# A change to a kernel

A Trainium2 kernel in raw Bass. Each change is traced through the code before it is run; then its result is given, and at the end why.

## The inputs

From the reference program:

~~~python
D_MODEL = 1024
BATCH = 1
SEQ = 512
DEPTH = 2
N_EVEN = (DEPTH + 1) // 2
N_ODD = DEPTH // 2
MLA_HEADS = 8
MLA_Q_RANK = 384
MLA_KV_RANK = 256
MLA_NOPE = 64
MLA_ROPE = 32
MLA_V = 64
MLA_QK = MLA_NOPE + MLA_ROPE
Q_BLOCK = 128
RET_HEADS = 8
RET_DK = 64
RET_DV = 64
RET_CHUNK = 128
RET_DECAY_BASE = 5.0
GLA_HEADS = 4
GLA_DK = 128
GLA_DV = 256
GLA_GATE_RANK = 16
GLA_TAU = 16.0
GLA_CHUNK = 64
D_FF = 2816
CONV_W = 3
ROPE_THETA = 10000.0
EPS = 1e-6
EVEN_SPLIT = (MLA_Q_RANK, MLA_KV_RANK, MLA_ROPE,
              RET_HEADS * RET_DK, RET_HEADS * RET_DK, RET_HEADS * RET_DV, RET_HEADS * RET_DV)
EVEN_IN = MLA_Q_RANK + MLA_KV_RANK + MLA_ROPE + 2 * RET_HEADS * RET_DK + 2 * RET_HEADS * RET_DV
EVEN_OUT = MLA_HEADS * MLA_V + RET_HEADS * RET_DV
ODD_SPLIT = (GLA_HEADS * GLA_DK, GLA_HEADS * GLA_DK, GLA_HEADS * GLA_DV, GLA_HEADS * GLA_DV,
             GLA_GATE_RANK, GLA_GATE_RANK)
ODD_OUT = GLA_HEADS * GLA_DV
D_MIX = D_MODEL
FOX_HEADS = 8
N_GROUPS = 4
def setup_inputs(seed=0):
    out = dict(first_inputs(seed))
    for name, value in second_inputs(seed + 1).items():
        if name != "x":
            out[name + "_2"] = value
    return out
def setup_inputs(seed=0):
    import zlib
    import numpy as np
    out = dict(_drawn_inputs(seed))
    spreads = {}
    factors = {'mla_q_norm': 8.0,
     'mla_kv_norm': 8.0,
     'mla_q_head_norm': 8.0,
     'mla_k_head_norm': 8.0,
     'ret_out_norm': 13.175,
     'gla_b_gate_fwd': 2.996,
     'gla_b_gate_bwd': 3.142,
     'gla_out_norm': 12.255,
     'ffn_conv_b': 2.75,
     's5_a_re_2': 64.0,
     's5_a_im_2': 31.928,
     's5_log_dt_2': 36.304,
     's5_b_re_2': 45.888,
     's5_b_im_2': 49.872,
     's5_c_re_2': 48.296,
     's5_c_im_2': 51.496,
     's5_b_glu_2': 200.0,
     'mlstm_conv_b_2': 48.455,
     'mlstm_i_bias_2': 64.0,
     'moe_b_group_2': 27.109,
     'moe_b_expert_2': 27.149,
     'ffn_norm': 4.205}
    for name, (base, spread) in spreads.items():
        noise = np.random.default_rng([zlib.crc32(name.encode()), seed]).standard_normal(out[name].shape)
        drawn = base * np.exp(spread * noise) if base else spread * noise
        out[name] = jnp.asarray(drawn.astype(out[name].dtype))
    for name, factor in factors.items():
        out[name] = (out[name] * factor).astype(out[name].dtype)
    return out
~~~

## The kernel

This version passes the check below. Parts that the changes do not touch are left out, as marked.

~~~python
from contextlib import ExitStack
import numpy as np
import concourse.bass as bass
from concourse import mybir
ALU = mybir.AluOpType
ACT = mybir.ActivationFunctionType
F32 = mybir.dt.float32
F16 = mybir.dt.float16
U32 = mybir.dt.uint32
I32 = mybir.dt.int32
AX = mybir.AxisListType.X
MUL, ADD, SUB, MAX, MIN = ALU.mult, ALU.add, ALU.subtract, ALU.max, ALU.min
S = 512
D = 1024
KT = 8
FF = 22
SLOT = 4096
NT = 50
MAGIC = 12582912.0
# ... lines 20 to 52 left out
WEIGHTS = (
# ... lines 54 to 58 left out
PER = {name: min(4, SLOT // (kt * 128)) for name, _, kt in WEIGHTS}
PER["w_odd_qk"] = 3
CHUNKS = [(name, t, min(t + PER[name], nt), kt) for name, nt, kt in WEIGHTS for t in range(0, nt, PER[name])]
# ... lines 62 to 64 left out
def place(name, t):
    return FIRST[name] + t // PER[name], t % PER[name]
class Sig:
    def __init__(self, sem):
        self.sem, self.n, self.at = sem, 0, {}
    def up(self, *event):
        self.n += 1
        self.at[event] = self.n
        return self.sem, 1
# ... lines 74 to 77 left out
    def mark(self, *event):
        self.at[event] = self.n
    def past(self, *event):
        return self.sem, self.at[event]
    def now(self):
        return self.sem, self.n
class Count(Sig):
    def past(self, *event):
        return self.sem, 0
# ... lines 87 to 94 left out
    def wait_ge(self, sem, value):
        if self.seen.get(id(sem), 0) < value:
            self.seen[id(sem)] = value
            self.e.wait_ge(sem, value)
class Parts:
    def __init__(self, hi, lo, inv, sig, tag, inv_at):
        self.hi, self.lo, self.inv, self.sig, self.tag, self.inv_at = hi, lo, inv, sig, tag, inv_at
    def ready(self, c):
        return self.sig.past("lo", self.tag, c)
class Kernel:
# ... lines 105 to 108 left out
        self.T = self.sb("T", [128, NT, S])
# ... lines 110 to 115 left out
        self.small = self.sb("small", [128, 320])
        self.sc = self.sb("sc", [128, 96])
        self.PB = [ctx.enter_context(nc.psum_tensor(f"PB{i}", [128, S], F32)) for i in range(8)]
# ... lines 119 to 122 left out
        self.as_hi = [self.AS[:, i, :] for i in range(KT)]
        self.as_lo = [self.AS[:, KT + i, :] for i in range(KT)]
# ... lines 125 to 128 left out
    def s(self, name):
        if name not in self.sigs:
            if name not in self.sems:
                self.sems[name] = self.ctx.enter_context(self.nc.semaphore(name))
            self.sigs[name] = self.kind(self.sems[name])
        return self.sigs[name]
# ... lines 135 to 137 left out
        for name, sig in old.items():
            self.s(name).at.update(sig.at)
    def t(self, i, p0=0, p1=128):
        return self.T[p0:p1, i, :]
# ... lines 142 to 144 left out
    def cst(self, name, p=128, a=0, n=None):
        c, w = CST[name]
        n = w if n is None else n
        return self.csts[0:p, c + a:c + a + n]
    def flat(self, t0, t1, n, p=128):
        return self.T[0:p, t0:t1, :].rearrange("p a b -> p (a b)")[:, 0:n]
    def quarters(self, i):
        _, t0, t1, kt = CHUNKS[i]
        n, j = (t1 - t0) * kt * 32, i % 2
        raw = [self.raw[:, j, n * q:n * q + n] for q in range(4)]
        hi = [self.WS[:, j, 0, n * q:n * q + n] for q in range(4)]
        lo = [self.WS[:, j, 1, n * q:n * q + n] for q in range(4)]
        return n, raw, hi, lo
    def split_cols(self, i):
        c = 16 * (i % 2)
        return (self.sc[:, c + a:c + b] for a, b in ((0, 4), (4, 8), (8, 9), (9, 10), (10, 11), (11, 12)))
    def weights(self, i):
        _, t0, t1, kt = CHUNKS[i]
        return [self.WS[:, i % 2, h, 0:(t1 - t0) * kt * 128].rearrange("p (t k c) -> p t k c", t=t1 - t0, k=kt)
                for h in range(2)]
    def tile_scale(self, i):
        return self.sc[:, 32 + i % 4:33 + i % 4]
# ... lines 167 to 169 left out
    def given_parts(self, stage, tag):
        sig = self.s(f"dve_{stage}")
        return Parts(self.as_hi, self.as_lo, self.sc[:, 41:42], sig, tag, sig.past("inv", tag))
# ... lines 173 to 180 left out
def act_square(k, e, w, i, q):
    n, raw, _, _ = k.quarters(i)
# ... lines 183 to 196 left out
def scale_of(e, w, sig, total, log2n, s, inv, tmp, *event):
    ti, si = tmp.bitcast(I32), s.bitcast(I32)
    e.tensor_scalar(ti, total.bitcast(I32), 23, None, ALU.logical_shift_right).then_inc(*sig.up("exponent", *event))
    w.wait_ge(*sig.now())
    e.tensor_scalar(ti, ti, -0.5, 130 + 63.5 + log2n / 2, MUL, ADD).then_inc(*sig.up("half", *event))
    w.wait_ge(*sig.now())
    e.tensor_scalar(si, ti, 23, None, ALU.logical_shift_left).then_inc(*sig.up("s", *event))
    w.wait_ge(*sig.now())
    e.reciprocal(inv, s).then_inc(*sig.up(*event))
def dve_scale(k, e, w, i):
    if i >= len(CHUNKS):
        return
    _, ar, tot, s, inv, tmp = k.split_cols(i)
    sig = k.s("dve_split")
    w.wait_ge(*k.s("pool_split").past("sum", i))
    e.tensor_reduce(tot, ar, AX, ADD).then_inc(*sig.up("total", i))
    w.wait_ge(*sig.now())
    scale_of(e, w, sig, tot, 19, s, inv, tmp, "scale", i)
def act_hi_quarter(k, e, w, i, q):
    _, raw, hi, _ = k.quarters(i)
    _, _, _, s, _, _ = k.split_cols(i)
    w.wait_ge(*k.s("dve_split").past("scale", i))
    if i >= 2:
        w.wait_ge(*k.s("pe_tile").past("chunk", i - 2))
    e.activation(hi[q], raw[q], ACT.Identity, scale=s).then_inc(*k.s("act_split").up("hi", i, q))
# ... lines 222 to 225 left out
def dve_lo_quarter(k, e, w, i, q):
    _, raw, hi, lo = k.quarters(i)
    _, _, _, s, _, _ = k.split_cols(i)
    w.wait_ge(*k.s("act_split").past("hi", i, q))
    e.scalar_tensor_tensor(lo[q], raw[q], s, hi[q], MUL, SUB).then_inc(*k.s("dve_split").up("lo", i, q))
# ... lines 231 to 241 left out
def pool_ahead(k, e, w, name, tiles):
    for t in tiles:
        i, q = place(name, t)
        if q == 0:
            pool_sum(k, e, w, i + 1)
def dve_ahead(k, e, w, name, t, act):
    i, q = place(name, t)
    if q == 0:
        _, _, _, _, inv, _ = k.split_cols(i)
        w.wait_ge(*act.inv_at)
        w.wait_ge(*k.s("dve_split").past("scale", i))
        e.tensor_tensor(k.tile_scale(i), inv, act.inv, MUL).then_inc(*k.s("dve_split").up("sc", i))
# ... lines 254 to 261 left out
def pe_tile(k, e, w, name, t, act, bank, first):
    i, q = place(name, t)
    kt = CHUNKS[i][3]
    wh, wl = k.weights(i)
    sig = k.s("pe_tile")
    w.wait_ge(*k.s("dve_split").past("lo", i, 3))
    for c in range(kt):
        if first:
            w.wait_ge(*act.ready(c))
        e.matmul(bank, wh[:, q, c, :], act.hi[c], start=c == 0, stop=False)
        e.matmul(bank, wh[:, q, c, :], act.lo[c], start=False, stop=False)
        m = e.matmul(bank, wl[:, q, c, :], act.hi[c], start=False, stop=c == kt - 1)
    m.then_inc(*sig.up(name, t))
    if q == CHUNKS[i][2] - CHUNKS[i][1] - 1:
        sig.mark("chunk", i)
def pe_rows(k, e, w, name, t0, q, act, bank, first):
    i, _ = place(name, t0)
    wh, wl = k.weights(i)
    sig = k.s("pe_tile")
# ... lines 281 to 292 left out
def act_evac(k, e, w, name, t, q=None):
    i, _ = place(name, t)
    w.wait_ge(*k.s("pe_tile").past(name, t, *(() if q is None else (q,))))
# ... lines 296 to 298 left out
    e.activation(out, src, ACT.Ln, scale=1.0 / n, bias=eps).then_inc(*sig.up("ln", *event))
    w.wait_ge(*sig.now())
    e.activation(out, out, ACT.Exp, scale=-0.5).then_inc(*sig.up(*event))
def act_root(e, x, n, eps, sig, *event):
    e.activation(x, x, ACT.Sqrt, scale=1.0 / n, bias=eps).then_inc(*sig.up("root", *event))
def act_square_sum(k, e, w, i, a, *event):
    w.wait_ge(*k.s("act_junk").now())
    e.activation(k.junk[:, 0:S], a, ACT.Square, accum_out=k.small[:, 256 + i:257 + i]).then_inc(*k.s("act_junk").up(*event))
# ... lines 307 to 319 left out
    which = NORM_GAIN[stage]
# ... lines 321 to 325 left out
def act_norm(k, e, w, stage, tmp):
    v, a = k.s(f"dve_{stage}"), k.s(f"act_{stage}")
    which = NORM_GAIN[stage]
    w.wait_ge(*k.s("dve_setup").past("gain"))
    for i in range(KT):
        w.wait_ge(*v.past("h", "norm", i))
        e.activation(k.as_hi[i], tmp[i % 2], ACT.Identity, scale=k.sc[:, 64 + which:65 + which]).then_inc(
            *a.up("hi", "norm", i))
def dve_scale_from(k, e, w, stage, tag, n, log2n, last):
    v, g = k.s(f"dve_{stage}"), k.s(f"pool_{stage}")
    sm = k.small
    w.wait_ge(*last)
    e.tensor_reduce(sm[:, 288:289], sm[:, 256:256 + n], AX, ADD).then_inc(*v.up("sum", tag))
    w.wait_ge(*g.past("total", tag))
    scale_of(e, w, v, sm[:, 289:290], log2n, k.sc[:, 40:41], k.sc[:, 41:42], sm[:, 290:291], "inv", tag)
def pool_total(k, e, w, stage, tag):
    v, g = k.s(f"dve_{stage}"), k.s(f"pool_{stage}")
    w.wait_ge(*v.past("sum", tag))
    e.partition_all_reduce(k.small[:, 289:290], k.small[:, 288:289], 128, bass.bass_isa.ReduceOp.add).then_inc(
        *g.up("total", tag))
def act_parts(k, e, w, stage, tag, tiles, hi):
    v, a = k.s(f"dve_{stage}"), k.s(f"act_{stage}")
    w.wait_ge(*v.past("inv", tag))
    for i, src in enumerate(tiles):
        e.activation(hi[i], src, ACT.Identity, scale=k.sc[:, 40:41]).then_inc(*a.up("hi", tag, i))
def dve_parts(k, e, w, stage, tag, tiles, hi, lo):
    v, a = k.s(f"dve_{stage}"), k.s(f"act_{stage}")
    w.wait_ge(*v.past("inv", tag))
    for i, src in enumerate(tiles):
# ... lines 355 to 361 stand in the diff
            w.wait_ge(*a.past("square", i))
            src = k.t(36 + i % 2)
        else:
            w.wait_ge(*v.past("out", i))
            src = k.x[i]
        e.matmul(k.PB[3][:, :], k.cst("ones"), src, start=i == 0, stop=i == KT - 1).then_inc(*p.up("total", i))
    for t in range(8):
        if t >= 4:
# ... lines 370 to 376 stand in the diff
        total(7)
def act_out(k, e, w, stage, name, then):
    v, a, p = k.s(f"dve_{stage}"), k.s(f"act_{stage}"), k.s(f"pe_{stage}")
    for t in range(8):
        act_ahead(k, e, w, name, t)
        if then == "rms":
            w.wait_ge(*v.past("out", t))
            if t >= 2:
                w.wait_ge(*p.past("total", t - 2))
            e.activation(k.t(36 + t % 2), k.x[t], ACT.Square).then_inc(*a.up("square", t))
        elif then == "sum":
            w.wait_ge(*v.past("out", t))
            act_square_sum(k, e, w, t, k.x[t], stage, "xsum", t)
def dve_out(k, e, w, stage, name, act):
    v = k.s(f"dve_{stage}")
    for t in range(8):
        dve_ahead(k, e, w, name, t, act)
        sc = act_evac(k, e, w, name, t)
        e.scalar_tensor_tensor(k.x[t], k.PB[OUT_BANKS[t % 4]][:, :], sc, k.x[t], MUL, ADD).then_inc(*v.up("out", t))
# ... lines 396 to 398 left out
    e.activation(t1, t1, ACT.Exp, scale=-1.0).then_inc(*sig.up("exp", *event))
# ... lines 400 to 444 left out
def even0_tiles(k):
    class At:
        rq, rk, rv, rg = ([k.t(i) for i in range(a, a + 4)] for a in (0, 4, 8, 12))
        cq, kro, ckv = [k.t(i) for i in (16, 17, 18)], k.t(19), [k.t(20), k.t(21)]
        tmp = [k.t(i) for i in range(22, 30)]
# ... lines 450 to 466 left out
        rows = [k.flat(22 + 2 * j, 24 + 2 * j, 768) for j in range(4)]
        kT, v, qT = [k.t(i) for i in range(8)], [k.t(8 + i) for i in range(4)], [k.t(34 + i) for i in range(8)]
        prob = [[k.wide8[:, 3 * u + i, :] for i in range(3)] for u in range(2)]
# ... lines 470 to 482 left out
def even0_pe(k, e, w):
    m, p, a, v, g = even0_tiles(k), k.s("pe_even0"), k.s("act_even0"), k.s("dve_even0"), k.s("pool_even0")
    PB = k.PB
# ... lines 486 to 667 left out
    def free(bank):
# ... lines 669 to 672 left out
def even0_act(k, e, w):
    m, p, a, v, g = even0_tiles(k), k.s("pe_even0"), k.s("act_even0"), k.s("dve_even0"), k.s("pool_even0")
    PB, H = k.PB, k.h
# ... lines 676 to 688 left out
        sc = act_evac(k, e, w, "w_in_even", t)
# ... lines 690 to 692 left out
        sc = act_evac(k, e, w, "w_in_even", 4, q)
# ... lines 694 to 703 left out
        e.activation(cos, cos, ACT.Sin, scale=-1.0, bias=k.col("halfpi")).then_inc(*a.up("cos", what))
# ... lines 705 to 707 left out
        sc = act_evac(k, e, w, "w_in_even", t)
# ... lines 709 to 715 left out
        sc = act_evac(k, e, w, "w_in_even", t)
# ... lines 717 to 741 left out
            w.wait_ge(*k.s("pe_tile").past("w_in_even", 21))
# ... lines 743 to 770 left out
    def prob(n, u):
        w.wait_ge(*v.past("top", n, u))
        if n >= 3:
            w.wait_ge(*p.past("turn", n - 3, u))
        if n >= 2:
            w.wait_ge(*v.past("diag", n - 2, u))
        e.activation(m.prob[u][n % 3], PB[MLA_SCORE[n % 2][u]][:, :], ACT.Exp, scale=-1.0, bias=m.low[u][n % 2],
                     accum_out=m.den[u][n % 2]).then_inc(*a.up("prob", n, u))
# ... lines 779 to 840 left out
    e.tensor_scalar(tmp, sin, 1.0 / TWO_PI, MAGIC, MUL, ADD).then_inc(*v.up("turns", what, 1))
    w.wait_ge(*v.now())
    e.tensor_scalar(tmp, tmp, MAGIC, None, SUB).then_inc(*v.up("turns", what, 2))
# ... lines 844 to 847 left out
    e.tensor_scalar(sin, sin, PI_IN, -PI_IN, MIN, MAX).then_inc(*v.up("angle", what))
def even0_dve(k, e, w):
    m, p, a, v, g = even0_tiles(k), k.s("pe_even0"), k.s("act_even0"), k.s("dve_even0"), k.s("pool_even0")
    PB, H = k.PB, k.h
# ... lines 852 to 882 left out
    for out, name, scale, rest in ((m.qcol, "qhn", -MLA_SCALE, -MLA_SCALE), (m.kcol, "khn", 1.0, 1.0)):
# ... lines 884 to 1011 left out
        e.tensor_copy(m.probT[1][n % 2], PB[1][:, :]).then_inc(*v.up("turn", n))
# ... lines 1013 to 1049 left out
    w.wait_ge(*k.s("pe_tile").past("w_in_even", 21))
# ... lines 1051 to 1059 left out
        stage, before = f"ffn{layer}", ("even0", "odd0")[layer]
        up, down = f"w_up{layer}", f"w_down{layer}"
        tmp = [k.t(36 + i) for i in range(3)]
# ... lines 1063 to 1065 left out
        hi = [k.t(i).bitcast(F16)[:, 0:S] for i in range(FF)]
        lo = [k.t(i).bitcast(F16)[:, S:2 * S] for i in range(FF)]
        then = "sum" if layer else "rms"
    sig = k.s(f"dve_{At.stage}")
    At.parts = Parts(At.hi, At.lo, k.sc[:, 41:42], sig, "hid", sig.past("inv", "hid"))
# ... lines 1071 to 1074 left out
    z5 = s5_at(k)
# ... lines 1076 to 1099 left out
    z5 = s5_at(k)
# ... lines 1101 to 1105 left out
        e.activation(z5.cs, z5.cs, ACT.Sin, scale=-1.0, bias=k.col("halfpi")).then_inc(*a.up("s5_cos"))
# ... lines 1107 to 1109 left out
        e.activation(z5.out[1][0], z5.out[1][0], ACT.Copy, scale=-1.0).then_inc(*a.up("s5_c"))
# ... lines 1111 to 1115 left out
    z5 = s5_at(k)
# ... lines 1117 to 1167 left out
        e.tensor_tensor(z5.f4, z5.f4, z5.kk, SUB).then_inc(*v.up("s5_f4"))
# ... lines 1169 to 1242 left out
    z5 = s5_at(k)
# ... lines 1244 to 1278 left out
        z5 = s5_at(k)
# ... lines 1280 to 1310 left out
        e.activation(m.hi[i], m.hid[i], ACT.Identity, scale=k.sc[:, 40:41]).then_inc(*a.up("hi", "hid", i))
# ... lines 1312 to 1317 left out
        z5 = s5_at(k)
# ... lines 1319 to 1349 left out
        tmp = [k.t(36 + i) for i in range(3)]
# ... lines 1351 to 1361 left out
        chunk = [k.t(37), k.t(38)]
        on = k.wide[:, 2048:3072]
# ... lines 1364 to 1374 left out
    back = 1 if h < 2 else 2
# ... lines 1376 to 1378 left out
    return k.PB[b[0 if q in (1, 2) else 1]][:, 256 * (q // 2):256 * (q // 2) + 256]
# ... lines 1380 to 1397 left out
def odd0_pe(k, e, w):
    m, p, a, v, g = odd0_at(k), k.s("pe_odd0"), k.s("act_odd0"), k.s("dve_odd0"), k.s("pool_odd0")
    PB = k.PB
# ... lines 1401 to 1487 left out
    def back(h):
        w.wait_ge(*a.past("on", h, 3))
        for i in range(2):
            for q in range(4):
                o = 256 * q + 128 * i
                x = e.transpose(gla_back(k, h, i)[:, 128 * q:128 * q + 128], m.on[:, o:o + 128], k.cst("ident"))
            x.then_inc(*p.up("back", h, i))
# ... lines 1495 to 1505 left out
    def free(bank):
        w.wait_ge(*v.past("head", 3, 1))
    pe_out(k, e, w, "odd0", "w_out_odd", k.given_parts("odd0", "mix"), "rms", free)
def odd0_act(k, e, w):
    m, p, a, v, g = odd0_at(k), k.s("pe_odd0"), k.s("act_odd0"), k.s("dve_odd0"), k.s("pool_odd0")
    PB, H = k.PB, k.h
# ... lines 1512 to 1514 left out
    def gate(h, s, d):
        z, _, tb = gate_banks(h, s)
# ... lines 1517 to 1535 left out
                w.wait_ge(*k.s("pe_tile").past("w_odd_v", 15))
# ... lines 1537 to 1549 left out
        sc = act_evac(k, e, w, "w_odd_qk", t)
# ... lines 1551 to 1562 left out
        sc = act_evac(k, e, w, "w_odd_v", t)
# ... lines 1564 to 1599 left out
def odd0_dve(k, e, w):
    m, p, a, v, g = odd0_at(k), k.s("pe_odd0"), k.s("act_odd0"), k.s("dve_odd0"), k.s("pool_odd0")
    PB, H = k.PB, k.h
    act = k.normed_parts("odd0", 2)
    dve_norm(k, e, w, "odd0", "mix_odd", m.tmp)
    def gate(h, s, d):
        z, ab, _ = gate_banks(h, s)
# ... lines 1607 to 1617 left out
            e.tensor_tensor(bb, bb, ax, SUB).then_inc(*v.up("gate", h, d))
# ... lines 1619 to 1668 left out
                    w.wait_ge(*k.s("pe_tile").past("w_odd_v", 15))
                    e.tensor_copy(new, ps).then_inc(*v.up("S", h, n, d))
# ... lines 1671 to 1675 left out
                    e.scalar_tensor_tensor(new, old, m.dec[h][d][:, c:c + 1], ps, MUL, ADD).then_inc(*v.up("S", h, n, d))
# ... lines 1677 to 1684 left out
def odd0_pool(k, e, w):
# ... lines 1686 to 1695 left out
    def gate(h, s, d):
# ... lines 1697 to 1710 left out
                w.wait_ge(*k.s("pe_tile").past("w_odd_v", 15))
# ... lines 1712 to 1731 left out
    m, stage = moe_at(k, layer), MIXER[layer]
# ... lines 1733 to 1751 left out
    stage = MIXER[layer]
# ... lines 1753 to 1763 left out
    m, stage = moe_at(k, layer), MIXER[layer]
# ... lines 1765 to 1775 left out
    e.tensor_tensor(m.parts, k.PB[7][:, :], k.t(38), MUL).then_inc(*v.up("parts"))
    for i in range(4):
        e.tensor_tensor(k.x[i], k.x[i], k.t(38), MUL).then_inc(*v.up("ln_scale", i))
def pool_layernorm(k, e, w, layer, *done):
    m, stage = moe_at(k, layer), MIXER[layer]
# ... lines 1781 to 1803 left out
    e.tensor_tensor(m.gwr[:, :, 0:20], m.wr, k.col("lng", 8 * row, n=8).unsqueeze(2).to_broadcast([128, 8, 20]), MUL).then_inc(
        *g.up("gain_route"))
    w.wait_ge(*a.past("ln_rstd"))
    w.wait_ge(*p.past("parts"))
    for i in range(4, KT):
        e.tensor_tensor(k.x[i], k.x[i], k.t(38), MUL).then_inc(*g.up("ln_scale", i))
def even1_at(k):
    class At:
        fq, fk = [k.t(i) for i in range(4)], [k.t(4 + i) for i in range(4)]
        vv = [k.t(8 + i) for i in range(4)]
        u = [k.t(i) for i in range(16, 20)]
        cum, c, t2, one = (k.t(i, 0, 8) for i in (20, 26, 27, 41))
        wf = k.flat(38, 39, 64).rearrange("p (k e) -> p k e", k=8)
        qsc = k.sc[:, 42:43]
        qT, kT = [k.t(24), k.t(25)], [k.t(26), k.t(27)]
        prob, probT = [k.wide8[:, i, :] for i in (2, 3, 6, 7)], [k.t(12), k.t(13)]
        rows = [k.t(i) for i in (23, 41, 38, 40)]
        low, den, inv = ([k.small[:, a + 4 * i:a + 4 * i + 4] for i in range(2)] for a in (224, 248, 312))
# ... lines 1822 to 1827 stand in the diff
        mag, r, kk, cs, sn, f4, mag4 = (k.small[:, 16 * i:16 * i + 16] for i in range(1, 8))
        dt = k.small[:, 224:240]
        lam = {1: (k.small[:, 128:144], k.small[:, 144:160]), 2: (k.small[:, 160:176], k.small[:, 176:192]),
               3: (k.small[:, 192:208], k.small[:, 208:224]), 4: (dt, mag)}
        t1, t2, nre, den = kk, cs, sn, r
        zr, zi = k.small[:, 240:256], k.small[:, 296:312]
# ... lines 1834 to 1840 left out
        turn = [(k.t(21), k.t(22)), (k.t(28), k.t(33)), (k.t(12), k.t(13)), (k.t(23), k.t(40))]
        scr = k.t(14), k.t(15)
        w = [[k.t(42 + q) for q in range(4)], [k.t(46 + q) for q in range(4)]]
    return At
FOX_SCORE, FOX_TURN, FOX_OUT, FOX_BACK = (0, 1, 3), (2, 6), (4, 5), 7
# ... lines 1846 to 1852 stand in the diff
    n = 4 * h + i - 3
# ... lines 1854 to 1868 stand in the diff
            w.wait_ge(*p.past("score", h - 2, 3))
        e.dma_start(m.qT[j][0:64, :], m.fq[h // 2][r, :]).then_inc(*k.s(f"in_head{j}").dma(h, "q"))
        e.dma_start(m.kT[j][0:64, :], m.fk[h // 2][r, :]).then_inc(*k.s(f"in_head{j}").dma(h, "k"))
        e.dma_start(m.kT[j][64:65, :], m.cum[h:h + 1, :]).then_inc(*k.s(f"in_head{j}").dma(h))
# ... lines 1873 to 1878 stand in the diff
def even1_pe(k, e, w):
    m, z5 = even1_at(k), s5_at(k)
    p, a, v, g = k.s("pe_even1"), k.s("act_even1"), k.s("dve_even1"), k.s("pool_even1")
    PB = k.PB
    act = k.given_parts("even1", "x")
    for t in range(4):
        if t == 2:
            w.wait_ge(*k.s("in_fox_f").past("w"))
            for c in range(KT):
                x = e.matmul(PB[3][0:8, :], m.wf[:, c, :], k.x[c], start=c == 0, stop=c == KT - 1)
# ... lines 1889 to 1891 left out
        pe_tile(k, e, w, "w_in_even_2", t, act, PB[t][:, :], t == 0)
    def drive(z):
# ... lines 1894 to 1896 left out
        else:
            w.wait_ge(*k.s("dve_ffn1").past("out", 7))
            w.wait_ge(*a.past("evac", 3))
        for c in range(4):
            for s in range(4):
                for q in range(4):
                    rows = slice(32 * q, 32 * q + 32)
# ... lines 1904 to 1909 left out
        pe_tile(k, e, w, "w_in_even_2", t, act, PB[t % 4][:, :], False)
# ... lines 1911 to 1946 left out
    def back(t):
        w.wait_ge(*v.past("divide", 2 * t + 1))
        w.wait_ge(*(a.past("back", t - 1) if t else v.past("y", 3)))
        for i in range(4):
            x = e.transpose(PB[FOX_BACK][:, 128 * i:128 * i + 128], m.rows[i][:, 128 * t:128 * t + 128], k.cst("ident"))
        x.then_inc(*p.up("back", t))
    def observe(c):
        w.wait_ge(*v.past(*(("y", c - 1) if c else ("s5_x", 1, 3))))
        for j in range(4):
            for q in range(4):
                rows = slice(32 * q, 32 * q + 32)
                o = 128 * c + 32 * j
                e.matmul(PB[7][rows, 128 * j:S], z5.kern[rows, o:o + 32], m.u[c][rows, 0:S - 128 * j], start=j == 0, stop=False,
                         skip_group_check=True)
        for t in range(4):
            for z in range(2):
                for q in range(4):
                    rows, st = slice(32 * q, 32 * q + 32), 32 * (4 * c + q)
                    w.wait_ge(*v.past("s5_state", q))
# ... lines 1966 to 1982 stand in the diff
            turn(h, i)
            if h == 7:
                gate(i)
# ... lines 1986 to 2003 stand in the diff
    p, a, v, g = k.s("pe_even1"), k.s("act_even1"), k.s("dve_even1"), k.s("pool_even1")
    PB = k.PB
    act_parts(k, e, w, "even1", "x", k.x, k.as_hi)
# ... lines 2007 to 2013 stand in the diff
        e.activation(si, si, ACT.Sin, scale=6.283184).then_inc(*a.up("sines", q))
    def s5_x(z):
        for q in (0, 2):
            w.wait_ge(*p.past("s5_x", z))
            e.activation(z5.w[z][q], PB[4 + q][:, :], ACT.Copy).then_inc(*a.up("s5_x", z, q))
    e.preload_act_table_set(SIN_SILU)
    for t in range(4):
        act_ahead(k, e, w, "w_in_even_2", t)
        sc = act_evac(k, e, w, "w_in_even_2", t)
        e.activation(m.u[t].rearrange("p (s c) -> p c s", s=4), PB[t][:, :].rearrange("p (c s) -> p c s", s=4),
                     ACT.Identity, scale=sc).then_inc(*a.up("evac", t))
# ... lines 2025 to 2027 left out
    act_log_sigmoid(k, e, w, a, m.c, m.cum, "fox_ln")
    s5_x(0)
    for t in range(4, 8):
        act_ahead(k, e, w, "w_in_even_2", t)
        act_evac(k, e, w, "w_in_even_2", t)
        w.wait_ge(*v.past("q_scale"))
        e.activation(m.fq[t - 4], PB[t % 4][:, :], ACT.Identity, scale=m.qsc).then_inc(*a.up("evac", t))
        if t == 4:
            s5_x(1)
    for t in range(8, 12):
        act_ahead(k, e, w, "w_in_even_2", t)
        sc = act_evac(k, e, w, "w_in_even_2", t)
        e.activation(m.fk[t - 8], PB[t % 4][:, :], ACT.Identity, scale=sc).then_inc(*a.up("evac", t))
    for q in range(4):
# ... lines 2042 to 2047 stand in the diff
        if h:
            w.wait_ge(*p.past("turn", h - 1, i))
        if h >= 2 and i == 0:
            w.wait_ge(*v.past("inv", h - 2))
        e.activation(m.prob[i][:, 0:n], PB[fox_score_bank(h, i)][:, 0:n], ACT.Exp, scale=-1.0,
                     bias=m.low[h % 2][:, i:i + 1], accum_out=m.den[h % 2][:, i:i + 1]).then_inc(*a.up("prob", h, i))
    def turn(h, i):
# ... lines 2055 to 2060 left out
        e.activation(m.probT[i % 2][:, 0:n], PB[FOX_TURN[i % 2]][:, 0:n], ACT.Copy).then_inc(*a.up("turn", h, i))
    def back(t):
        w.wait_ge(*p.past("back", t))
        e.activation(m.mix[t], PB[FOX_BACK][:, :], ACT.Copy).then_inc(*a.up("back", t))
    def gelu(i):
        w.wait_ge(*v.past("y", i))
# ... lines 2067 to 2081 stand in the diff
                act_hi_quarter(k, e, w, out, i)
        if h == 4:
            for i in range(4):
# ... lines 2085 to 2113 stand in the diff
    m, z5 = even1_at(k), s5_at(k)
    p, a, v, g = k.s("pe_even1"), k.s("act_even1"), k.s("dve_even1"), k.s("pool_even1")
    PB = k.PB
    act = k.given_parts("even1", "x")
    dve_scale_from(k, e, w, "even1", "x", 8, 19, k.s("act_junk").past("ffn1", "xsum", 7))
    dve_parts(k, e, w, "even1", "x", k.x, k.as_hi, k.as_lo)
# ... lines 2120 to 2123 left out
    def rotate(q, what, back):
        (co, si), (x, y) = z5.turn[q], z5.scr
        ur, ui = z5.w[0][q], z5.w[1][q]
        w.wait_ge(*v.now())
        e.tensor_tensor(x, ur, si, MUL).then_inc(*v.up(what, q, 0))
        e.tensor_tensor(y, ui, si, MUL).then_inc(*v.up(what, q, 1))
        w.wait_ge(*v.past(what, q, 0))
        e.tensor_tensor(ur, ur, co, MUL).then_inc(*v.up(what, q, 2))
        w.wait_ge(*v.past(what, q, 1))
        e.tensor_tensor(ui, ui, co, MUL).then_inc(*v.up(what, q, 3))
        w.wait_ge(*v.past(what, q, 2))
        e.tensor_tensor(ur, ur, y, SUB if back else ADD).then_inc(*v.up(what, q, 4))
        w.wait_ge(*v.past(what, q, 3))
        e.tensor_tensor(ui, ui, x, ADD if back else SUB).then_inc(*v.up(what, q))
# ... lines 2138 to 2141 left out
    def states(q):
        w.wait_ge(*v.past("state_in", q))
        for z in range(2):
            x = z5.w[z][q]
            for c in range(4):
                cc, st = slice(128 * c, 128 * c + 128), 4 * c + q
# ... lines 2148 to 2155 stand in the diff
            w.wait_ge(*v.now())
            e.tensor_scalar(m.t2, m.c, 0.0, None, MIN).then_inc(*v.up("fox_min"))
    s5_x(0)
    dve_ahead(k, e, w, "w_in_even_2", 4, act)
    i = place("w_in_even_2", 4)[0]
    w.wait_ge(*k.s("dve_split").past("sc", i))
    e.tensor_scalar(m.qsc, k.tile_scale(i), -0.125, None, MUL).then_inc(*v.up("q_scale"))
    w.wait_ge(*v.past("fox_min"))
    w.wait_ge(*a.past("fox_ln"))
    e.tensor_tensor(m.c, m.t2, m.cum, SUB).then_inc(*v.up("fox_gate"))
    w.wait_ge(*v.now())
    w.wait_ge(*g.past("one"))
    e.tensor_tensor_scan(m.cum, m.one, m.c, 0.0, MUL, ADD).then_inc(*v.up("cum"))
# ... lines 2169 to 2175 left out
    def top(h, i):
        n = 128 * i + 128
        w.wait_ge(*p.past("score", h, i))
        if h >= 2 and i == 0:
            w.wait_ge(*a.past("prob", h - 2, 3))
        e.tensor_reduce(m.low[h % 2][:, i:i + 1], PB[fox_score_bank(h, i)][:, 0:n], AX, MIN).then_inc(*v.up("top", h, i))
    def seen(c):
        w.wait_ge(*p.past("observe", c))
        e.scalar_tensor_tensor(m.ys[c].rearrange("p (c s) -> p s c", s=4), m.u[c].rearrange("p (s c) -> p s c", s=4),
                               k.col("s5_d", c), PB[7][:, :].rearrange("p (s c) -> p s c", s=4), MUL, ADD).then_inc(*v.up("y", c))
    def turn(h, i):
# ... lines 2187 to 2189 left out
        e.tensor_copy(m.probT[i % 2][:, 0:n], PB[FOX_TURN[i % 2]][:, 0:n]).then_inc(*v.up("turn", h, i))
    def divide(h):
        j = h % 2
        w.wait_ge(*a.past("prob", h, 3))
        e.reciprocal(m.inv[j], m.den[j]).then_inc(*v.up("inv", h))
        w.wait_ge(*v.now())
        w.wait_ge(*p.past("value", h, 3))
        for i in range(4):
# ... lines 2198 to 2207 stand in the diff
            if h in DVE_TURNS:
# ... lines 2209 to 2236 stand in the diff
def even1_pool(k, e, w):
    m, z5 = even1_at(k), s5_at(k)
    p, a, v, g = k.s("pe_even1"), k.s("act_even1"), k.s("dve_even1"), k.s("pool_even1")
# ... lines 2240 to 2273 stand in the diff
ORDER = (0, 1, 2, 15, 3, 4, 14, 5, 6, 13, 7, 8, 12, 9, 11, 10)
IDS_AFTER = {1: 3, 3: 1, 5: 2}
MIXER = ("even1", "odd1")
FAR = 1e30
LAST_OUT = ("w_out_even_2", "w_out_odd_2")
def moe_slots(k, layer):
    i = place(LAST_OUT[layer], 7)[0]
# ... lines 2281 to 2306 left out
    w.wait_ge(*k.s("pe_tile").past("chunk", i))
    sp_moe_up(k, e, w, layer, 1, 1)
    sp_moe_down(k, e, w, layer, 1, 1)
def moe_at(k, layer):
    class At:
        stage, row = f"moe{layer}", 2 * layer + 1
# ... lines 2313 to 2330 left out
        bias, parts = k.T[:, 46, 320:340], k.t(44)
        ml, rest, cum64 = (k.T[:, 47, a:a + 64].rearrange("p (q e) -> p q e", q=4) for a in (160, 224, 288))
        before = k.T[:, 46, 384:448].rearrange("p (q e) -> p q e", q=4)
        fresh, cum = k.T[:, 47, 400:416], k.T[:, 47, 416:432]
# ... lines 2335 to 2379 left out
    PB = k.PB
# ... lines 2381 to 2416 left out
    def up(b):
        for u in range(2):
            w.wait_ge(*k.s(f"in_up{slot(b, u)}" if experts(b) else f"in_more_up{slot(b, u)}").past(layer, b))
        w.wait_ge(*a.past("turn", b))
        w.wait_ge(*v.past("turn", b))
        if b >= 2:
            w.wait_ge(*v.past("hid", b - 2))
        for c in range(KT):
            for u in range(2):
                r = slice(64 * u, 64 * u + 64)
                x = e.matmul(PB[2 + b % 2][r, :], m.xT[b % 2][:, 128 * c + 64 * u:128 * c + 64 * u + 64],
                             m.gu[slot(b, u)][:, 512 * c:512 * c + 512], start=c == 0, stop=c == KT - 1,
                             skip_group_check=True)
        x.then_inc(*p.up("up", b))
# ... lines 2431 to 2474 left out
    PB = k.PB
# ... lines 2476 to 2538 left out
def moe_dve(k, e, w, layer):
    m = moe_at(k, layer)
    p, a, v, g = (k.s(f"{n}_{m.stage}") for n in ("pe", "act", "dve", "pool"))
    PB = k.PB
    def wide(a, n=4):
        return a.unsqueeze(2).to_broadcast([128, 4, n])
    def first(n, src, mx, eq, cum, fresh):
# ... lines 2546 to 2553 left out
        e.scalar_tensor_tensor(flat, cum, 1.0, flat, ALU.is_equal, MUL).then_inc(*v.up("first", n))
# ... lines 2555 to 2572 left out
    e.tensor_tensor(m.before[:, 1, :], m.both[:, 0, :], m.both[:, 1, :], ADD).then_inc(*v.up("before", 1))
# ... lines 2574 to 3235 left out
~~~

## The check

Each version is built for the chip and then run in the instruction-level simulator with its race detector on. The run must end, and the outputs must be finite and agree with the reference within bounds. A version can fail by a data race, a semaphore race, a deadlock, NaN or inf, wrong values, a read of memory that it has not written, or a refusal by the build. The simulator fills memory that was never written with NaN and refuses most reads of bytes that still belong to an earlier tile.

## Change 1, to the kernel above

~~~diff
--- before.py
+++ after.py
@@ -355,7 +355,7 @@
         w.wait_ge(*a.past("hi", tag, i))
         e.scalar_tensor_tensor(lo[i], src, k.sc[:, 40:41], hi[i], MUL, SUB).then_inc(*v.up("lo", tag, i))
 OUT_BANKS = (4, 5, 6, 7)
-def pe_out(k, e, w, stage, name, act, then, free):
+def pe_out(k, e, w, stage, name, act, then, free, tile=pe_tile):
     v, a, p = k.s(f"dve_{stage}"), k.s(f"act_{stage}"), k.s(f"pe_{stage}")
     def total(i):
         if then == "rms":
@@ -370,7 +370,7 @@
             w.wait_ge(*v.past("out", t - 4))
         else:
             free(OUT_BANKS[t])
-        pe_tile(k, e, w, name, t, act, k.PB[OUT_BANKS[t % 4]][:, :], t == 0)
+        tile(k, e, w, name, t, act, k.PB[OUT_BANKS[t % 4]][:, :], t == 0)
         if t and then in ("rms", "mean"):
             total(t - 1)
     if then in ("rms", "mean"):
@@ -1822,6 +1822,13 @@
         ys = [k.t(14), k.t(15), k.t(21), k.t(22)]
         gate = u
         mix = k.h
+        s, undo = [k.sc[:, 88 + i:89 + i] for i in range(2)], [k.sc[:, 90 + i:91 + i] for i in range(2)]
+        sums, totals, tmp = (k.small[:, a:a + 2] for a in (288, 290, 292))
+        hi = [k.t(i).bitcast(F16)[:, 0:S] for i in (36, 37, 39)] + k.as_hi[3:]
+        lo = [k.t(i).bitcast(F16)[:, S:2 * S] for i in (36, 37, 39)] + k.as_lo[3:]
+    sig = k.s("dve_even1")
+    At.glu = Parts(k.as_hi, k.as_lo, At.undo[0], sig, "y", sig.past("inv", "mix"))
+    At.parts = Parts(At.hi, At.lo, At.undo[1], sig, "mix", sig.past("inv", "mix"))
     return At
 def s5_at(k):
     class At:
@@ -1846,7 +1853,8 @@
 GLU_BANKS = (0, 1, 3, 0)
 DVE_TURNS = (2, 3, 4, 5, 6, 7)
 OBSERVE = {0: 0, 1: 1, 2: 2, 3: 3}
-FOX_BACKS = {4: (0, 1), 6: (2,)}
+FOX_BACKS = {5: 0, 6: 2}
+MIX_ORDER = (0, 1, 2, 4, 5, 6, 7, 3)
 def fox_score_bank(h, i):
     return FOX_SCORE[(4 * h + i) % 3]
 def fox_score_past(h, i):
@@ -1854,15 +1862,17 @@
     return (n // 4, n % 4) if n >= 0 else None
 def by_pair(a):
     return a.rearrange("p (s c) -> p s c", s=16)
+def by_step(a):
+    return a.rearrange("p (c n) -> p c n", c=4)
 def by_q(a, q):
     return a.rearrange("p (c q) -> p q c", q=4)[:, q, :]
 def even1_sp(k, e, w):
     m = even1_at(k)
     p, a, v, g = k.s("pe_even1"), k.s("act_even1"), k.s("dve_even1"), k.s("pool_even1")
     sp_ahead(k, e, w, "w_in_even_2", range(16))
+    w.wait_ge(*g.past("ones"))
+    w.wait_ge(*v.past("cum"))
     w.wait_ge(*a.past("evac", 11))
-    w.wait_ge(*v.past("cum"))
-    w.wait_ge(*g.past("ones"))
     for h in range(8):
         j, r = h % 2, slice(64 * (h % 2), 64 * (h % 2) + 64)
         if h >= 2:
@@ -1873,6 +1883,7 @@
     sp_ahead(k, e, w, "w_glu", range(4))
     w.wait_ge(*k.s("pe_tile").past("w_glu", 3))
     w.wait_ge(*k.s("dve_even1").past("glu", 3))
+    w.wait_ge(*p.past("back", 3))
     sp_moe_weights(k, e, w, 0)
     sp_ahead(k, e, w, "w_out_even_2", range(4))
     sp_moe_fourth(k, e, w, 0)
@@ -1966,17 +1977,18 @@
                     x = e.matmul(PB[7][rows, 128 * t + 1:128 * t + 128], z5.out[z][t + 1][:, st:st + 32],
                                  z5.w[z][q][:, 128 * c:128 * c + 127], start=False, stop=t == 3 and z == 1, skip_group_check=True)
         x.then_inc(*p.up("observe", c))
-    glu = k.given_parts("even1", "y")
     def gate(t):
         if t == 3:
             w.wait_ge(*a.past("glu_gate", 0))
         else:
             w.wait_ge(*v.past("y", 3))
             w.wait_ge(*a.past("prob", 7, 3))
-        pe_tile(k, e, w, "w_glu", t, glu, PB[GLU_BANKS[t]][:, :], t == 0)
+        pe_tile(k, e, w, "w_glu", t, m.glu, PB[GLU_BANKS[t]][:, :], t == 0)
     for i in range(4):
         score(0, i)
     for h in range(8):
+        if h == 6:
+            back(1)
         for i in range(4):
             if h < 7:
                 score(h + 1, i)
@@ -1986,18 +1998,34 @@
             if i:
                 value(h, i - 1)
         if h in FOX_BACKS:
-            for t in FOX_BACKS[h]:
-                back(t)
+            back(FOX_BACKS[h])
         value(h, 3)
         if h in OBSERVE:
             observe(OBSERVE[h])
-    back(3)
     def free(bank):
-        w.wait_ge(*a.past("glu_gate", 3))
-        w.wait_ge(*a.past("back", 3))
-        w.wait_ge(*v.past("divide", 7))
-        w.wait_ge(*v.past("turn", 7, 3))
-    pe_out(k, e, w, "even1", "w_out_even_2", k.given_parts("even1", "mix"), "mean", free)
+        if bank in FOX_OUT:
+            w.wait_ge(*v.past("divide", 6 + FOX_OUT.index(bank)))
+        elif bank in FOX_TURN:
+            w.wait_ge(*v.past("turn", 7, 3))
+        else:
+            w.wait_ge(*a.past("back", 3))
+            w.wait_ge(*a.past("glu_gate", 3))
+    def tile(k, e, w, name, t, act, bank, first):
+        i, q = place(name, t)
+        wh, wl = k.weights(i)
+        w.wait_ge(*k.s("dve_split").past("lo", i, 3))
+        for n, c in enumerate(MIX_ORDER):
+            if first and n == 4:
+                back(3)
+            if first:
+                w.wait_ge(*act.ready(c))
+            e.matmul(bank, wh[:, q, c, :], act.hi[c], start=n == 0, stop=False)
+            e.matmul(bank, wh[:, q, c, :], act.lo[c], start=False, stop=False)
+            x = e.matmul(bank, wl[:, q, c, :], act.hi[c], start=False, stop=n == KT - 1)
+        x.then_inc(*k.s("pe_tile").up(name, t))
+        if q == CHUNKS[i][2] - CHUNKS[i][1] - 1:
+            k.s("pe_tile").mark("chunk", i)
+    pe_out(k, e, w, "even1", "w_out_even_2", m.parts, "mean", free, tile)
     pe_layernorm(k, e, w, 0)
 def even1_act(k, e, w):
     m, z5 = even1_at(k), s5_at(k)
@@ -2007,7 +2035,7 @@
     w.wait_ge(*k.s("pe_tile").past("w_down1", 7))
     def sines(q):
         co, si = z5.turn[q]
-        w.wait_ge(*g.past("angle", q))
+        w.wait_ge(*v.past("angle", q))
         e.activation(co, si, ACT.Abs).then_inc(*a.up("abs", q))
         w.wait_ge(*a.now())
         e.activation(co, co, ACT.Sin, scale=-6.283184, bias=k.col("halfpi")).then_inc(*a.up("cos", q))
@@ -2042,6 +2070,9 @@
         act_ahead(k, e, w, "w_in_even_2", 12 + q)
         sc = act_evac(k, e, w, "w_in_even_2", 12, q)
         e.activation(m.vv[q], PB[q][:, :], ACT.Identity, scale=sc).then_inc(*a.up("rows", q))
+        if q:
+            w.wait_ge(*a.past("rows", q - 1))
+            act_square_sum(k, e, w, 3 + q, m.vv[q - 1], "even1", "v", q - 1)
     def prob(h, i):
         n = 128 * i + 128
         w.wait_ge(*v.past("top", h, i))
@@ -2067,15 +2098,26 @@
         e.activation(m.ys[i], m.ys[i], ACT.Gelu_apprx_tanh).then_inc(*a.up("gelu", i))
         w.wait_ge(*a.now())
         act_square_sum(k, e, w, i, m.ys[i], "even1", "y", i)
+    def hi(c):
+        if c < 3:
+            w.wait_ge(*p.past("observe", 3))
+        elif c == 3:
+            w.wait_ge(*k.s("pe_tile").past("w_glu", 3))
+        else:
+            w.wait_ge(*p.past("turn", 7, 3))
+        w.wait_ge(*(v.past("glu", c - 4) if c >= 4 else a.past("back", c)))
+        e.activation(m.hi[c], m.mix[c], ACT.Identity, scale=m.s[1]).then_inc(*a.up("hi", "mix", c))
     for i in range(4):
         prob(0, i)
+    act_square_sum(k, e, w, 7, m.vv[3], "even1", "v", 3)
     out = place("w_out_even_2", 0)[0]
-    for h in range(8):
+    for h in range(7):
+        if h == 6:
+            back(1)
         for i in range(4):
             if h not in DVE_TURNS:
                 turn(h, i)
-            if h < 7:
-                prob(h + 1, i)
+            prob(h + 1, i)
             if h == 3:
                 act_square(k, e, w, out, i)
             if h == 4:
@@ -2085,29 +2127,24 @@
                 gelu(i)
             e.preload_act_table_set(LN_EXP)
         if h in FOX_BACKS:
-            for t in FOX_BACKS[h]:
-                back(t)
+            back(FOX_BACKS[h])
         if h == 5:
-            act_parts(k, e, w, "even1", "y", m.ys, k.as_hi)
-    w.wait_ge(*v.past("sum", "y"))
-    for t in range(3):
-        w.wait_ge(*a.past("back", t))
-        act_square_sum(k, e, w, t, m.mix[t], "even1", "mix", t)
+            w.wait_ge(*v.past("inv", "mix"))
+            for i in range(4):
+                e.activation(k.as_hi[i], m.ys[i], ACT.Identity, scale=m.s[0]).then_inc(*a.up("hi", "y", i))
+            hi(0)
+    hi(1)
+    hi(2)
     for t in range(4):
         sc = act_evac(k, e, w, "w_glu", t)
         e.activation(m.gate[t], PB[GLU_BANKS[t]][:, :], ACT.Sigmoid, scale=sc, bias=k.col("b_glu", t)).then_inc(
             *a.up("glu_gate", t))
-        if t:
-            w.wait_ge(*v.past("glu", t - 1))
-            act_square_sum(k, e, w, 3 + t, m.mix[3 + t], "even1", "mix", 3 + t)
+    for t in range(3):
+        hi(4 + t)
     e.preload_act_table_set(LN_EXP)
+    hi(7)
     back(3)
-    w.wait_ge(*a.past("back", 3))
-    act_square_sum(k, e, w, 3, m.mix[3], "even1", "mix", 3)
-    w.wait_ge(*v.past("glu", 3))
-    act_square_sum(k, e, w, 7, m.mix[7], "even1", "mix", 7)
-    w.wait_ge(*k.s("pe_tile").past("w_glu", 3))
-    act_parts(k, e, w, "even1", "mix", m.mix, k.as_hi)
+    hi(3)
     act_out(k, e, w, "even1", "w_out_even_2", "mean")
     act_layernorm(k, e, w, 0)
 def even1_dve(k, e, w):
@@ -2148,8 +2185,22 @@
                 mag = z5.mag4[:, st:st + 1].to_broadcast([128, 128])
                 e.tensor_tensor_scan(x[:, cc], mag, x[:, cc], 0.0, MUL, ADD).then_inc(*v.up("scan", q, z, c))
         rotate(q, "s5_state", True)
+    def angle(q):
+        co, si = z5.turn[q]
+        w.wait_ge(*k.s("dve_ffn1").past("s5_f4"))
+        e.tensor_tensor(by_step(si), k.cst("ramp").unsqueeze(1).to_broadcast([128, 4, 128]),
+                        by_q(z5.f4, q).unsqueeze(2).to_broadcast([128, 4, 128]), MUL).then_inc(*v.up("turns", q))
+        w.wait_ge(*v.now())
+        e.tensor_scalar(co, si, MAGIC, MAGIC, ADD, SUB).then_inc(*v.up("whole", q))
+        w.wait_ge(*v.now())
+        e.tensor_tensor(si, si, co, SUB).then_inc(*v.up("angle", q))
+    angle(0)
+    angle(1)
     for t in range(4):
         dve_ahead(k, e, w, "w_in_even_2", t, act)
+        if t == 0:
+            angle(2)
+            angle(3)
         if t == 1:
             w.wait_ge(*p.past("fox_f"))
             e.tensor_scalar(m.c, PB[3][0:8, :], k.col("fox_fb", 0, 0, 8), None, ADD).then_inc(*v.up("fox_z"))
@@ -2198,10 +2249,29 @@
             o = 64 * i
             e.tensor_scalar(m.rows[i][:, 64 * h:64 * h + 64], PB[FOX_OUT[j]][:, o:o + 64], m.inv[j][:, i:i + 1], None,
                             MUL).then_inc(*v.up("divide", h))
+    def glu(t):
+        w.wait_ge(*a.past("glu_gate", t))
+        w.wait_ge(*p.past("observe", 3))
+        e.tensor_tensor(m.mix[4 + t], m.ys[t], m.gate[t], MUL).then_inc(*v.up("glu", t))
+    def dve_glu_lo():
+        i = place("w_glu", 0)[0]
+        _, _, _, _, inv, _ = k.split_cols(i)
+        w.wait_ge(*k.s("dve_split").past("scale", i))
+        w.wait_ge(*v.past("inv", "mix"))
+        e.tensor_tensor(k.tile_scale(i), inv, m.glu.inv, MUL).then_inc(*k.s("dve_split").up("sc", i))
+        for c in range(4):
+            w.wait_ge(*a.past("hi", "y", c))
+            e.scalar_tensor_tensor(k.as_lo[c], m.ys[c], m.s[0], k.as_hi[c], MUL, SUB).then_inc(*v.up("lo", "y", c))
+    def lo(c):
+        w.wait_ge(*a.past("hi", "mix", c))
+        e.scalar_tensor_tensor(m.lo[c], m.mix[c], m.s[1], m.hi[c], MUL, SUB).then_inc(*v.up("lo", "mix", c))
     for i in range(4):
         top(0, i)
     out = place("w_out_even_2", 0)[0]
     for h in range(8):
+        if h == 7:
+            for c in range(3):
+                lo(c)
         for i in range(4):
             if h < 7:
                 top(h + 1, i)
@@ -2209,28 +2279,25 @@
                 turn(h, i)
             if h == 5:
                 dve_lo_quarter(k, e, w, out, i)
+            if h == 7 and i:
+                glu(i - 1)
         divide(h)
         if h in OBSERVE:
             seen(OBSERVE[h])
         if h == 3:
             dve_scale(k, e, w, out)
         if h == 5:
-            dve_scale_from(k, e, w, "even1", "y", 4, 18, k.s("act_junk").past("even1", "y", 3))
-            dve_parts(k, e, w, "even1", "y", m.ys, k.as_hi, k.as_lo)
-            i = place("w_glu", 0)[0]
-            _, _, _, _, inv, _ = k.split_cols(i)
-            w.wait_ge(*k.s("dve_split").past("scale", i))
-            w.wait_ge(*v.past("inv", "y"))
-            e.tensor_tensor(k.tile_scale(i), inv, k.given_parts("even1", "y").inv, MUL).then_inc(*k.s("dve_split").up("sc", i))
-    for t in range(4):
-        w.wait_ge(*a.past("glu_gate", t))
-        w.wait_ge(*p.past("turn", 7, 3))
-        w.wait_ge(*p.past("back", 3))
-        e.tensor_tensor(m.mix[4 + t], m.ys[t], m.gate[t], MUL).then_inc(*v.up("glu", t))
-    dve_scale_from(k, e, w, "even1", "mix", 8, 19, k.s("act_junk").past("even1", "mix", 7))
-    dve_parts(k, e, w, "even1", "mix", m.mix, k.as_hi, k.as_lo)
+            w.wait_ge(*k.s("act_junk").past("even1", "y", 3))
+            e.tensor_reduce(m.sums[:, 0:1], k.small[:, 256:260], AX, ADD).then_inc(*v.up("sum", "y"))
+            e.tensor_reduce(m.sums[:, 1:2], k.small[:, 256:264], AX, ADD).then_inc(*v.up("sum", "mix"))
+            w.wait_ge(*g.past("total", "mix"))
+            scale_of(e, w, v, m.totals, 18, k.sc[:, 88:90], k.sc[:, 90:92], m.tmp, "inv", "mix")
+            dve_glu_lo()
+    glu(3)
+    for c in (4, 5, 6, 7, 3):
+        lo(c)
     w.wait_ge(*g.past("grow", 7))
-    dve_out(k, e, w, "even1", "w_out_even_2", k.given_parts("even1", "mix"))
+    dve_out(k, e, w, "even1", "w_out_even_2", m.parts)
     dve_layernorm(k, e, w, 0)
 def pool_grow(k, e, sig, i):
     e.tensor_scalar(k.x[i], k.x[i], ALPHA, None, MUL).then_inc(*sig.up("grow", i))
@@ -2240,34 +2307,22 @@
     pool_total(k, e, w, "even1", "x")
     w.wait_ge(*k.s("pe_tile").past("w_down1", 7))
     e.dma_start(k.flat(38, 39, 64), k.ins["w_fox_f"]).then_inc(*k.s("in_fox_f").dma("w"))
+    w.wait_ge(*g.now())
     e.memset(m.one, 1.0).then_inc(*g.up("one"))
-    def angle(q):
-        co, si = z5.turn[q]
-        w.wait_ge(*k.s("dve_ffn1").past("s5_f4"))
-        e.tensor_tensor(si.rearrange("p (c n) -> p c n", c=4), k.cst("ramp").unsqueeze(1).to_broadcast([128, 4, 128]),
-                        by_q(z5.f4, q).unsqueeze(2).to_broadcast([128, 4, 128]), MUL).then_inc(*g.up("turns", q))
+    for i in range(2):
         w.wait_ge(*g.now())
-        e.tensor_scalar(co, si, MAGIC, MAGIC, ADD, SUB).then_inc(*g.up("whole", q))
-        w.wait_ge(*g.now())
-        e.tensor_tensor(si, si, co, SUB).then_inc(*g.up("angle", q))
-    angle(0)
-    angle(1)
-    pool_ahead(k, e, w, "w_in_even_2", range(4))
-    angle(2)
-    angle(3)
-    pool_ahead(k, e, w, "w_in_even_2", range(4, 16))
+        e.memset(m.qT[i][64:65, :], 1.0).then_inc(*g.up("ones"))
+    w.wait_ge(*g.now())
+    pool_ahead(k, e, w, "w_in_even_2", range(16))
     w.wait_ge(*k.s("pool_split").now())
-    for i in range(2):
-        e.memset(m.qT[i][64:65, :], 1.0).then_inc(*g.up("ones"))
-        w.wait_ge(*g.now())
     w.wait_ge(*v.past("lo", "x", KT - 1))
     w.wait_ge(*p.past("fox_f"))
     for i in range(KT):
         pool_grow(k, e, g, i)
     w.wait_ge(*g.now())
     pool_sum(k, e, w, place("w_out_even_2", 0)[0])
-    pool_total(k, e, w, "even1", "y")
-    pool_total(k, e, w, "even1", "mix")
+    w.wait_ge(*v.past("sum", "mix"))
+    e.partition_all_reduce(m.totals, m.sums, 128, bass.bass_isa.ReduceOp.add).then_inc(*g.up("total", "mix"))
     pool_ahead(k, e, w, "w_out_even_2", range(8))
     pool_layernorm(k, e, w, 0, p.past("back", 3), v.past("lo", "mix", KT - 1))
 NE, NU, NB = 16, 32, 16
~~~

### Trace

1. Hunks in order.
- `pe_out` gains `tile=pe_tile`.
- `even1_at` adds scale columns `sc[:,88:92]`, `small[:,288:294]`, fp16 `hi`/`lo` in tiles 36, 37, 39 plus `as_hi[3:]`/`as_lo[3:]`, and the `Parts` `glu` and `parts`.
- `FOX_BACKS` becomes 5→0, 6→2; `MIX_ORDER` and `by_step` are new.
- SP reorders three waits and adds `p.past("back", 3)`.
- PE puts `back(1)` at the head of h=6, `back(3)` inside output tile 0, and gives `free` per-bank waits.
- ACT sums squares of `vv`, adds `hi(c)`, cuts the loop to `range(7)`, drops the squares of `mix`.
- DVE takes over `angle`, makes one two-column scale, and gains `glu`, `lo`, `dve_glu_lo`.
- Pool loses `angle`, does the memsets early, does one reduction for both totals.

2. Scale columns. `sums` is 288:290, `totals` 290:292, `tmp` 292:294, disjoint; `zi` begins at 296. Writers of 256..263: the `vv` squares go to `3 + q` = 4, 5, 6 and then 7, gelu squares to 0..3. DVE waits `act_junk` at `("even1","y",3)`, issued last on ACT's FIFO queue, so all eight columns are written. ACT passed `v.past("inv", "x")` before overwriting the old column values.

3. Is bounding `mix` by v and y numerically sound? Gated y is at most |y|, and an attention row is a weighted mean of v. `scale_of` sets s near 8/rms, with log2n 18 instead of 19 only a factor near 1.4. fp16 hi plus lo has ample range. The scale is a power of two and `undo` is its reciprocal, so the result is right.

4. Does the square of `vv[3]` follow its write? No direct `a.past("rows", 3)` is taken. `prob(0,2)` waits `top(0,2)`, which waits `score(0,2)`. That score writes bank `FOX_SCORE[2]` = 3, the bank the evacuation of row 3 reads. The wait in `score` is left out, but a bank overwrite there needs that ordering in any version that passes, so the chain reaches `rows 3`.

5. `angle` on DVE. Each step after the first has `w.wait_ge(*v.now())`; f4 waits `s5_f4`. Tiles 21, 12 and 13 held `hid` parts read by `w_down1`; DVE's `dve_out` for that stage waits `pe_tile` `("w_down1", 7)` through `act_evac`, so it is past that. ACT now waits `v.past("angle", q)` before overwriting `co`. `angle(2)` and `angle(3)` come after `dve_ahead(0)`, which needs ACT's work ahead for t=0 through Pool's sum. The positions of the `sines` calls are left out. Operands are plain fp32 SBUF.

6. Pool memsets of `qT[i][64:65]` (tiles 24, 25) come earlier, after `pe_tile` `("w_down1", 7)`. Whether an s5 operand still lives there is in left-out lines; no printed line puts one there. SP still waits `ones`, `cum` and `evac 11`.

7. hi/lo memory. For c<3 the tiles 36, 37, 39 wait `p.past("observe", 3)`. c=3 overwrites `as_hi[3]`, read by `w_glu`, and waits `("w_glu", 3)`. c≥4 waits `p.past("turn", 7, 3)`, matching `prob` buffers in `wide8` rows 2, 3, 6, 7 if those share AS. Each `lo(c)` waits `a.past("hi", "mix", c)`, inheriting the same protection. `s` and `undo` were written before ACT's `v.past("inv","mix")`.

8. Deadlock, h=5. PE `back(0)` needs `divide 1` and `y 3`. DVE `divide(5)` needs `value(5,3)`, issued after that back. DVE then waits Pool's total, Pool waits `("sum","mix")`. ACT runs prob(6,0..3), `back(0)`, then waits `inv mix`. None of these waits on ACT's later work. h=6: PE `back(1)` needs `divide 3` and ACT `back 0`; ACT evacuates it at its own h=6 head. PE score(7,3) needs prob(7,0), issued after ACT's `hi(0)`, which needs only `observe 3` and `back 0`.

9. Deadlock, h=7. DVE starts with `lo(0..2)`, needing ACT `hi(2)`, which needs `back 2`, issued by PE at the end of h=6. DVE i=1 runs turn(7,1) and then `glu(0)`, needing PE `gate(0)`, which follows only turn(7,0). PE `gate(3)` needs `glu_gate 0`. DVE i=3 needs `gate(2)`; `glu(3)` follows `divide(7)`. All advance.

10. Output tile 0. PE consumes c = 0, 1, 2, 4, then `back(3)`, then 5, 6, 7, 3. ACT order is hi 4..6, hi 7, `back(3)`, hi 3; DVE order is lo 4..7, 3. `lo(3)` needs ACT `back(3)`, which needs PE `back(3)`, which needs `divide 7` only and the earlier back. No cycle. SP's new wait on `back 3` delays the next loads, yet tile 0's chunk was already squared at h=3.

11. Banks after the old `free` waits were removed. Bank 4 waits `divide 6`, bank 5 `divide 7`, bank 6 `turn(7,3)`, bank 7 `back 3` and `glu_gate 3`. Does `total(0)` overwrite bank 3 while ACT reads gate 2 there? Tile 0 waits `ready(6)`, hence hi 6, `glu 2` and `glu_gate 2`; closed. The Trainium skill's PSUM page makes two engines in one bank and quadrant an error; `back(3)` in bank 7 beside an open group in bank 4 uses another bank.

12. Removed DVE waits: `glu` dropped `turn(7,3)` and `back 3`, gaining `observe 3`. It writes `k.h[4..7]`, which back never reads; SP took over the `back 3` wait explicitly.

13. Is `v.past("lo", "mix", KT - 1)` in `pool_layernorm` now too early? `lo(3)` is the last one, after `lo(7)`. If Pool writes `k.h[3]` there, the named wait alone does not cover it. Before it Pool runs `pool_ahead(..., range(8))`, whose t=4 sum needs ACT squares. If those follow ACT's hi quarters of the second output chunk, they need a `dve_scale` that DVE issues in `dve_out`, after `lo(3)`. VectorE's queue is strict FIFO by the Trainium skill's PSUM page. The bodies are left out, so this stays a residual risk without a shown conflict.

14. Names. `given_parts("even1","y")` and `"inv","y"` have no printed readers left. `past("inv","mix")` in `even1_at` resolves as the ffn `Parts` do, from the counting run.

15. Weighing: no printed line shows a fault. The riskiest new access is `lo(3)`, reading `k.h[3]` beside Pool's layernorm start, closed only through the chain of step 13; next are the tiles of steps 5 and 6. Should it fail, a data race is likeliest; the forecast is a pass.

Verdict before the run: it passes the check (chance of passing: 70 in 100).

### Result

The version passed the check. It also gave the right result on a Trainium2 chip.

## Why change 1 passed

A near version failed with a data race:

~~~text
RaceCondition: Single-core race (core 0)
WRITE(T) without proper synchronization with prior op READ(T) which is PE instruction #6494, but this WRITE is only synchronized with PE instructions through #6481. The current op is SDMA packets on HWDGE queue of SP (qSPDynamicHW) engines 0,1,2,3,4,5,6,7,8,9,10,11,12,13,14,15 (#96 on engine 0).
Prior Instruction I-7589 :  PE Matmult out=[dt.float32@PB7_set:[[512, 128], [1, 128]]] in=[dt.float32@csts_set:[[1472, 128], [1, 128]], dt.float32@T_set+12160:[[25600, 128], [1, 128]]] start_tensor_calc=True stop_tensor_calc=True is_transpose=True tile_size=(128, 128) tile_position=(0, 0) 
[cut]
~~~

From that version to this one:

~~~diff
--- before.py
+++ after.py
@@ -1884,4 +1884,5 @@
     w.wait_ge(*k.s("pe_tile").past("w_glu", 3))
     w.wait_ge(*k.s("dve_even1").past("glu", 3))
+    w.wait_ge(*p.past("back", 3))
     sp_moe_weights(k, e, w, 0)
     sp_ahead(k, e, w, "w_out_even_2", range(4))
~~~

The weak place is the reuse of tiles of `T` while `back(3)` still reads them.

In the near version's message the matmul's input starts at `T` element 12160 = 23·512 + 384. With `rows = [k.t(i) for i in (23, 41, 38, 40)]`, that is `m.rows[0]`, columns 384 to 511, transposed into PB7: `back(3)`, i = 0. The racing write is an SP DMA into `T`, ordered with PE only through #6481, while the read is #6494. The message does not name the line; the writer is likely in `sp_moe_weights`, whose body is left out.

Before change 1, DVE's gating took `w.wait_ge(*p.past("back", 3))`, so SP's wait on `past("glu", 3)` covered those reads. The change drops that wait from `glu` and moves `back(3)` into output tile 0, after four of its eight c steps. `glu 3` then says nothing about `back(3)`.

The one differing line, `w.wait_ge(*p.past("back", 3))` in `even1_sp`, orders SP directly behind the last transpose, which carries the increment. The rule, from message and code: a DMA that reuses a tile whose last reader is an instruction of another engine must be ordered, directly or through a chain, behind the completion of that reader.

The trace in hindsight. Step 12 decided it: "SP took over the `back 3` wait explicitly". It lists the waits dropped from `glu` and the line that replaces one, but never says that a later DMA overwrites a tile of `rows` (tile 23 in the message). Step 15 names `lo(3)` as riskiest; the near run shows the SP write instead.

Steps 4, 5, 6, 7 and 13 rested partly on left-out lines: the wait in `score`, where `sines` stands, what lives in tiles 24 and 25, whether `prob` shares AS, and the Pool layernorm. The pass settles those doubts for the checker.

To carry over. When a reader is moved later, or a wait is dropped from an instruction whose semaphore others wait on, list every engine that relied on that semaphore as proof the reader had finished, DMA loads reusing the tiles included.
